# A change to a kernel

A Trainium2 kernel in raw Bass. Each change is traced through the code before it is run; then its result is given, and at the end why.

## The inputs

From the reference program:

~~~python
D_MODEL = 1024
BATCH = 1
SEQ = 256
DEPTH = 4
GRID_W = 64
CTX_LEN = 256
N_MIXERS = 3
N_A = (DEPTH + 2) // 3
N_B = (DEPTH + 1) // 3
N_C = DEPTH // 3
SSM_EXPAND = 2
SSM_D_INNER = SSM_EXPAND * D_MODEL
SSM_HEAD_DIM = 64
SSM_HEADS = SSM_D_INNER // SSM_HEAD_DIM
SSM_STATE = 128
SSM_GROUPS = 8
SSM_CONV = 5
SSM_CHUNK = 128
SSM_BC_DIM = SSM_GROUPS * SSM_STATE
SSM_CONV_DIM = SSM_D_INNER + 2 * SSM_BC_DIM
SSM_IN_DIM = SSM_D_INNER + SSM_CONV_DIM + 2 * SSM_HEADS
ATTN_HEADS = 16
ATTN_KV_HEADS = 4
ATTN_HEAD_DIM = 64
ATTN_WIDTH = ATTN_HEADS * ATTN_HEAD_DIM
ATTN_KV_WIDTH = ATTN_KV_HEADS * ATTN_HEAD_DIM
ATTN_IN_DIM = ATTN_WIDTH + 2 * ATTN_KV_WIDTH + ATTN_WIDTH
ATTN_Q_BLOCK = 128
ROPE_THETA = 10000.0
POOL_WIDTH = 2 * D_MODEL
POOL_WINDOWS = (2, 4, 8, 16)
POOL_GROUPS = len(POOL_WINDOWS)
POOL_GROUP_DIM = POOL_WIDTH // POOL_GROUPS
DEEPNORM_ALPHA = (2 * DEPTH) ** 0.25
DEEPNORM_BETA = (8 * DEPTH) ** -0.25
LN_EPS = 1e-5
RMS_EPS = 1e-6
F32 = jnp.float32
~~~

The reference program's inputs, by name, type and shape:

~~~text
x: float32 [1, 256, 1024]
c: float32 [1, 1024]
ctx: float32 [1, 256, 1024]
c_ctx: float32 [1024]
mod_w: float32 [4, 1024, 3072]
mod_b: float32 [4, 3072]
ln_g: float32 [4, 1024]
ln_b: float32 [4, 1024]
ssm_w_in: float32 [2, 1024, 6208]
ssm_conv_w: float32 [2, 5, 4096]
ssm_conv_b: float32 [2, 4096]
ssm_dt_bias: float32 [2, 2, 32]
ssm_a_log: float32 [2, 2, 32]
ssm_d: float32 [2, 32]
ssm_norm_g: float32 [2, 2048]
ssm_w_out: float32 [2, 2048, 1024]
attn_w_in: float32 [1, 1024, 2560]
attn_q_norm: float32 [1, 64]
attn_k_norm: float32 [1, 64]
attn_w_out: float32 [1, 1024, 1024]
pool_w_in: float32 [1, 1024, 4096]
pool_group_w: float32 [1, 4, 512, 512]
pool_scale: float32 [1, 2048]
pool_w_out: float32 [1, 2048, 1024]
~~~

## The kernel

This version passes the check below. Parts that the changes do not touch are left out, as marked.

~~~python
import math
def backbone(nc, ins, out, depth=4):
    import concourse.bass as bass
    from concourse import mybir
    from contextlib import ExitStack
    F32, F32R = mybir.dt.float32, mybir.dt.float32r
    ACT, ALU = mybir.ActivationFunctionType, mybir.AluOpType
    ds = bass.ds
    D = ins["x"].shape[2]
    KT = D // 128
    NT = 4
    TOK = NT * 128
    SEG = TOK // 2
    DI = ins["ssm_norm_g"].shape[1]
    HEADS = ins["ssm_d"].shape[1]
    GRP = 8
    HG = HEADS // GRP
    PH = DI // HEADS
    GW = HG * PH
    BCW = GRP * 128
    DEEP = 4
    ALPHA = float((2 * DEEP) ** 0.25)
    LN_EPS, RMS_EPS = 1e-5, 1e-6
    UNIT = 1024
    RS, WS = 4, 4
    NH, NKV, HD = 16, 4, 64
# ... lines 27 to 30 left out
    MOD_PIECES = 3 * D // 256
    MODS_AT = (0, 2, 4, 8, MOD_PIECES)
    ctx = ExitStack()
    def sb(name, shape, dt=F32, at=ctx):
        return at.enter_context(nc.sbuf_tensor(name, shape, dt))
    def sem(name):
        return ctx.enter_context(nc.semaphore(name))
    resid = sb("resid", [128, NT, D])
    h_hi = sb("h_hi", [128, KT, TOK], F32R)
    h_lo = sb("h_lo", [128, KT, TOK], F32R)
    raw = sb("raw", [128, RS, UNIT])
# ... lines 42 to 44 left out
    sqs = hf[:, :, :].rearrange("p (a k) n -> p a (k n)", a=2)
    mod_rows = sb("mod_rows", [128, 256])
    mod_col = sb("mod_col", [128, 2, 3 * KT, 2])
    ab = sb("ab", [128, 2, 2, KT])
    par = sb("par", [128, 5, 128])
    ident = sb("ident", [128, 128])
# ... lines 51 to 65 left out
    xc = sb("xc", [128, 4, TOK], at=mam)
    ys = sb("ys", [128, 16, TOK], at=mam)
# ... lines 68 to 72 left out
    BT = sb("BT", [128, NT, 128], at=mam)
    cb = sb("cb", [128, 2, NT, 128], at=mam)
    xw = sb("xw", [128, 3, 2, GW], at=mam)
    xcc = sb("xcc", [128, TOK], at=mam)
    Wa = sb("Wa", [128, 2, HG, 128], at=mam)
    Wb = sb("Wb", [128, 2, HG, 128], at=mam)
    Hs = sb("Hs", [128, 3, 2, GW], at=mam)
# ... lines 80 to 83 left out
    dtb_b = sb("dtb_b", [128, 2 * HEADS], at=mam)
# ... lines 85 to 88 left out
    kk = sb("kk", [128, NT, NKV, 2, HD], at=mam)
# ... lines 90 to 102 left out
    up = sb("up", [128, 2, 2, UW], at=mam)
# ... lines 104 to 111 left out
    rows = sb("rows", [128, 5, 128], at=mam)
# ... lines 113 to 115 left out
    bank = [ps[:, b, :] for b in range(8)]
    pair = [ps[:, 2 * n:2 * n + 2, :].rearrange("p b n -> p (b n)") for n in range(4)]
    cum_dram = nc.dram_tensor("cum_scratch", (2 * HEADS, TOK), F32, kind="Internal").ap()
    raw_full = [sem(f"raw_full{q}") for q in range(RS)]
# ... lines 120 to 125 stand in the diff
    class Tally:
        def __init__(self, s, n=0):
            self.sem, self.n = s, n
        def inc(self, instruction):
            instruction.then_inc(self.sem, 1)
            self.n += 1
            return self
        def wait(self, engine, back=0):
            engine.wait_ge(self.sem, self.n - back)
    def last_layer(L):
        return L == DEEP - 1
    def out_tiles(L):
        return [2, 3] if last_layer(L) else [0, 1, 2, 3]
    def chunks(L):
        return 8 if L % 3 == 1 else 16
# ... lines 141 to 151 left out
    def add(kind, *key):
        if key in W_PLACED:
            return
        mine = w_units if kind == "w" else m_units
        items.append((kind, len(mine), key))
        mine.append((key, len(items) - 1))
# ... lines 158 to 165 stand in the diff
            add("w", L, "dt", 0, 0)
            for i in range(GRP):
                add_piece("w", L, "x", i)
# ... lines 169 to 178 stand in the diff
            for g in range(NKV):
# ... lines 180 to 190 left out
        else:
            for g in range(4):
                for t in range(2):
                    add_piece("w", L, "u", (g, t))
                for t in range(2):
                    add_piece("w", L, "z", (g, t))
# ... lines 197 to 203 stand in the diff
        add_early(L, (0, 1, 2) if L % 3 == 1 else (2,))
    W_OF = {key: n for n, (key, _) in enumerate(w_units)}
    R_OF = {key: r for key, r in w_units}
    IS_EARLY = {(L, *key): u for L in EARLY for u, key in enumerate(EARLY[L])}
    ring = [key for key, _ in w_units if key not in IS_EARLY]
    RING_OF = {key: n for n, key in enumerate(ring)}
    M_OF = {key: n for n, (key, _) in enumerate(m_units)}
    MR_OF = {key: r for key, r in m_units}
    def w_in_view(w, c0, width, k0, k1):
        return w[:, ds(c0, width)].rearrange("(k p) n -> p k n", p=128)[:, k0:k1, :]
    def load_item(key, slot):
        dst = raw[:, slot, :]
        L, what, i, a = key
        j = L // 3
        d = dst.rearrange("p (k n) -> p k n", n=256)
        half = slice(4 * a, 4 * a + 4)
# ... lines 220 to 244 left out
    LOADS = []
    for r, (kind, n, key) in enumerate(items):
        LOADS.append((LOADS[r - RS] if r >= RS else 0) + 16 * len(load_item(key, 0)))
# ... lines 248 to 265 stand in the diff
            names = ("kv_p q_p g_p turn_p_ sc_p pt_p pv_p out_p acc_p tab_loaded"
# ... lines 267 to 270 left out
        for n in names:
            s[n] = sem(f"{n}{L}")
# ... lines 273 to 275 left out
        s["base"]["resid_d"] = 2 * sum(len(out_tiles(l + 1)) for l in range(L))
# ... lines 277 to 279 left out
    head = {"base": {n: 0 for n in NORM_COUNTS}}
    for n in HEAD_COUNTS:
        head[n] = norm_sems[n]
    def used(key):
        L, what, i, a = key
# ... lines 285 to 315 left out
    def act_split(act, *key, width=UNIT):
        r = R_OF[key]
        act.wait_ge(raw_full[r % RS], LOADS[r])
        w_place_free(act, key)
        act.activation(w_place(key)[0][:, 0:width], raw[:, r % RS, 0:width], ACT.Copy).then_inc(hi_done, 1)
    def dve_split(dve, *key, width=UNIT):
        r = R_OF[key]
        hi, lo = w_place(key)
        dve.wait_ge(raw_full[r % RS], LOADS[r])
        dve.wait_ge(hi_done, W_OF[key] + 1)
        dve.tensor_tensor(lo[:, 0:width], raw[:, r % RS, 0:width], hi[:, 0:width].bitcast(F32),
                          ALU.subtract).then_inc(lo_done, 1)
# ... lines 328 to 339 left out
    def act_split2(act, *key):
        for a in range(2):
            act_split(act, *key, a)
    def dve_split2(dve, *key):
        for a in range(2):
            dve_split(dve, *key, a)
# ... lines 346 to 348 left out
    def three_pass(pe, o, hi_s, lo_s, hi_m, lo_m, first, last):
        pe.matmul(o, hi_s, hi_m, start=first, stop=False)
        pe.matmul(o, hi_s, lo_m, start=False, stop=False)
        return pe.matmul(o, lo_s, hi_m, start=False, stop=last)
    def project(pe, o, key, t, done, t0=0, t1=TOK):
        for k in range(KT):
            if k % 4 == 0:
                hi, lo = pe_unit(pe, *key, k // 4)
# ... lines 357 to 359 left out
            if done is not None and ((t == 1 and k == KT // 2 - 1) or k == KT - 1):
                last.then_inc(done, 1)
    def mod_at(L, q):
# ... lines 363 to 374 stand in the diff
        if n:
            act.wait_ge(mod_turned, n)
        act.activation(mod_rows[:, :], bank[b][:, 0:256], ACT.Copy).then_inc(mod_rows_done, 1)
    def pe_mod_turn(pe, L, q, b, col=0):
        pe.wait_ge(mod_rows_done, mod_at(L, q) + 1)
        for t in range(2):
            last = pe.matmul(bank[b][:, col + 2 * t:col + 2 * t + 2], mod_rows[:, 128 * t:128 * t + 128], pick[:, :],
                             start=True, stop=True)
        last.then_inc(mod_turned, 1)
    def dve_mod_col(dve, L, q, b, col=0):
        dve.wait_ge(mod_turned, mod_at(L, q) + 1)
        bias = par[:, 0, 24 * L + 2 * q:24 * L + 2 * q + 2].unsqueeze(2).broadcast_to((128, 2, 2))
        dve.tensor_tensor(mod_col[:, L % 2, 2 * q:2 * q + 2, :],
                          bank[b][:, col:col + 4].rearrange("p (t s) -> p t s", s=2), bias,
                          ALU.add).then_inc(mod_done, 1)
# ... lines 390 to 399 left out
    def y_done(L, g, name):
        ops = y_ops(L)
        return len(ops) * g + ops.index(name) + 1
    def scan_jobs(L):
        return ([] if last_layer(L) else ["in01", "it01"]) + ["in23", "it2", "it3"]
# ... lines 405 to 412 stand in the diff
        return 6 * i - 2 + (k if i < GRP else k - 4)
    def proj_bank(i, k):
        return bank[proj_index(i, k) % 4]
    def proj_bank_free(eng, L, i, k):
        s = lay[L]
# ... lines 418 to 424 stand in the diff
            eng.wait_ge(s["tap_d"], 16 * j + 4 * kind + 4)
        else:
            eng.wait_ge(s["z_a"], 2 * (j - 1) + kind - 3)
    def c_of(g):
        return xcc[:, :] if g % 2 else xc[:, 3, :]
    def ssd_project(pe, L, i, k):
        s = lay[L]
# ... lines 432 to 438 stand in the diff
        s = lay[L]
        for t in range(3):
# ... lines 441 to 443 left out
            if g and last_layer(L):
                pe.wait_ge(s["h_d"], 5 * g)
# ... lines 446 to 500 left out
    def pe_scan_lat(pe, L, g):
        s = lay[L]
        pe.wait_ge(s["h_d"], 5 * g + 5)
# ... lines 504 to 509 left out
        pe_inter(pe, L, g, 7, (3, 2, 0), (3, 1, 1))
# ... lines 511 to 521 stand in the diff
            if i == 0:
# ... lines 523 to 530 left out
            if has_ssd:
# ... lines 532 to 552 stand in the diff
        ssd_project(pe, L, GRP, 4)
        pe_turn_inputs(pe, L, g)
        ssd_project(pe, L, GRP, 5)
        pe_turn_y(pe, L, g - 1)
# ... lines 557 to 574 stand in the diff
                             start=True, stop=True)
        last.then_inc(s["ss_p"], 1)
    def ssd_act_step(act, L, i):
        s = lay[L]
# ... lines 579 to 586 stand in the diff
                if i >= 2:
                    act.wait_ge(s["scan_p"], scan_done(L, i - 2, "it3"))
                dst, a = c_of(i), t0
            else:
                if g >= 0:
                    act.wait_ge(s["t1_p"], 4 * g + (4 if k == 2 else k + 1))
                dst, a = xc[:, k, :], 0
            what = "x" if k < 2 else "bc"
            act.wait_ge(s[what + "_p"], 3 * i + 1 + 2 * (k % 2))
            act.activation(dst[:, a:], proj_bank(i, k)[:, a:], ACT.Identity, scale=gp[:, i, 6 * k + 2:6 * k + 3],
                           bias=gp[:, i, 6 * k + 5:6 * k + 6]).then_inc(s["tap_a"], 1)
# ... lines 598 to 604 left out
        def turned():
            for t in range(3):
# ... lines 607 to 613 left out
                dst = xT[:, :, 128 * t:128 * t + 128] if t < 2 else BT[:, :, :]
                act.activation(dst, bank[4 + t].rearrange("p (c n) -> p c n", n=128),
                               ACT.Copy).then_inc(s["turned_a"], 1)
        def cb_dt(n):
# ... lines 618 to 621 left out
            for h in range(HG):
                last = act.activation(Wb[:, n % 2, h, :], cb[:, 1, c, :], ACT.Copy,
                                      scale=sg[:, g, 48 + 4 * c + h:49 + 4 * c + h])
# ... lines 625 to 630 left out
        def squares(o):
# ... lines 632 to 638 stand in the diff
            turned()
            cb_dt(0)
# ... lines 641 to 646 stand in the diff
                act_split(act, L, "out", c, 0)
            squares(g - 1)
# ... lines 649 to 654 stand in the diff
            return
        if i:
            act_split2(act, L, "bc", i)
        else:
            act.wait_ge(s["dt_d"], DT_D.index("gp") + 1)
# ... lines 660 to 672 left out
            squares(i - 2)
# ... lines 674 to 680 stand in the diff
            z_silu(g, 0)
# ... lines 682 to 686 left out
        else:
            act_split2(act, L, "z", i)
# ... lines 689 to 695 stand in the diff
        s = lay[L]
# ... lines 697 to 704 stand in the diff
        def taps(k):
# ... lines 706 to 708 left out
            for n, tap in enumerate((0, 1, 3, 4)):
                d = tap - 2
                lo, hi = max(0, -d), SEG - max(0, d)
# ... lines 712 to 749 left out
                T["h_d"].inc(dve.tensor_copy(Hs[:, 0, :, :], p))
# ... lines 751 to 753 left out
            T["h_d"].inc(dve.tensor_tensor(
                Hs[:, k, :, :].rearrange("p d (h q) -> p (d h) q", q=PH),
                Hs[:, k - 1, :, :].rearrange("p d (h q) -> p (d h) q", q=PH),
                by_head(e, (128, 8, PH)), ALU.mult))
            T["h_d"].wait(dve)
            T["h_d"].inc(dve.tensor_tensor(Hs[:, k, :, :], Hs[:, k, :, :], p, ALU.add))
# ... lines 760 to 764 left out
        flat = lambda c: y[:, c:c + 2, :].rearrange("p c n -> p (c n)")
# ... lines 766 to 784 left out
        if not has_in:
# ... lines 786 to 797 left out
            for c in range(4):
# ... lines 799 to 804 stand in the diff
                y_ctx(g)
# ... lines 806 to 811 stand in the diff
        if i >= 2:
# ... lines 813 to 834 left out
        taps(2)
# ... lines 836 to 842 stand in the diff
                weigh_steps(n)
# ... lines 844 to 846 left out
        else:
            dve_split2(dve, L, "z", i)
            for c in (0, 1):
                dve_split(dve, L, "out", c, 0)
# ... lines 851 to 857 stand in the diff
            if g:
                pool.wait_ge(s["scan_p"], scan_done(L, g - 1, "in01" if c < 2 else "in23"))
            for d in range(2):
                r0 = HEADS * d + HG * g
                src = cum_dram[r0:r0 + HG, 128 * c:128 * c + 128].partition_broadcast(128)
                pool.dma_start(cum_b[:, c, d, :, :], src).then_inc(s["cum_loaded"][c], 16)
    def ssd_pool_step(pool, L, g):
        s = lay[L]
        t0 = SEG if last_layer(L) else 0
        first, nc = first_chunk(L), n_chunks(L)
        if not g:
            if L:
# ... lines 870 to 876 stand in the diff
# ... lines 877 to 882 left out
            last.then_inc(s["xw_g"], 1)
# ... lines 884 to 910 left out
    def pool_squares(pool, L, o):
        s = lay[L]
# ... lines 913 to 936 stand in the diff
        dtA = t256(Wb, 2)
        for tt in range(NT):
# ... lines 939 to 950 left out
    DT_D = ["gp", "v", "nabs", "w", "r", "zero", "num", "den", "inv", "numu", "pos", "log1p", "dt", "dtA",
# ... lines 952 to 957 stand in the diff
        act.activation(t256(Wa, 1), t256(Wa, 1), ACT.Exp).then_inc(s["dt_a"], 1)
        act.wait_ge(s["dt_d"], DT_D.index("w") + 1)
        act.activation(t256(Wb, 0), t256(Wa, 2), ACT.Ln).then_inc(s["dt_a"], 1)
        act_split2(act, L, "bc", 0)
# ... lines 962 to 968 stand in the diff
        act.activation(t256(Wa, 1), bank[7][:, 0:256], ACT.Exp).then_inc(s["dt_a"], 1)
        act.activation(t256(Wa, 2), bank[5][:, 0:256], ACT.Exp).then_inc(s["dt_a"], 1)
    def ssd_dve_start(dve, L):
# ... lines 972 to 974 left out
        def op(name, instruction):
            assert DT_D[len(done)] == name
            done.append(name)
            instruction.then_inc(s["dt_d"], 1)
# ... lines 979 to 982 left out
        b4 = lambda ap: ap.unsqueeze(1).broadcast_to((128, NT, 2 * HEADS))
        q4 = lambda ap: ap.rearrange("p (c n) -> p c n", c=NT)
        for tap in range(6):
# ... lines 986 to 989 left out
            for t in range(2):
                dve.tensor_copy(gp[:, :, 6 * t + tap:6 * t + tap + 1],
# ... lines 992 to 1010 stand in the diff
        op("inv", dve.reciprocal(r, r))
        op("numu", dve.tensor_tensor(lnw, lnw, e, ALU.mult))
        op("pos", dve.tensor_scalar(v, v, 0.0, None, ALU.max))
        need("pos")
        op("log1p", dve.tensor_tensor(lnw, lnw, r, ALU.mult))
# ... lines 1016 to 1022 stand in the diff
            dve_resid(dve, L - 1, (2, 3))
        dve.wait_ge(s["cum_p"], 1)
# ... lines 1025 to 1031 stand in the diff
        def fill(o, src, c, d):
            q = src[:, 64 * c + HEADS * d:64 * c + HEADS * d + HEADS].rearrange("p (g h) -> p g h", h=HG)
# ... lines 1034 to 1053 left out
        for t, src in ((dtb_b, ins["ssm_dt_bias"][j]), (alog_b, ins["ssm_a_log"][j])):
# ... lines 1055 to 1066 left out
        t0 = SEG if last_layer(L) else 0
# ... lines 1068 to 1081 left out
        t0 = SEG if last_layer(L) else 0
        dve.wait_ge(s["yhi_a"], c + 1)
        hi = yhi_of(L, c)[:, t0:].bitcast(F32)
# ... lines 1085 to 1094 left out
        tiles, nk = out_tiles(L), chunks(L)
        hi, lo = pe_unit(pe, L, "out", c, 0)
        order = first_tiles(L) if c < 4 else list(range(len(tiles)))
# ... lines 1098 to 1101 left out
        for half in range(2):
# ... lines 1103 to 1141 left out
    def pe_begin(pe, L, part):
        s = lay[L]
        pe_tiles_ready(pe, L, 2)
        if L % 3 == 1:
            for tt in range(2):
                if part == 0:
                    tok_tile(pe, (0, 1), (L, "k", 0), tt, s["kv_p"])
                else:
                    tok_tile(pe, (2, 3), (L, "v", 0), tt, s["kv_p"])
        elif L % 3 == 2:
# ... lines 1152 to 1158 stand in the diff
    def act_out(act, L, c0=0):
# ... lines 1160 to 1164 left out
    def dve_out(dve, L, c0=0):
# ... lines 1166 to 1172 left out
    def pe_gate(pe, L):
        s = lay[L]
        pe.wait_ge(mod_done, MOD_PIECES * (L + 1))
        for n in range(gates(L)):
            st, half = (n // 2 if gates(L) == 4 else 1), n % 2
# ... lines 1178 to 1199 left out
        for n, tt in enumerate(out_tiles(L + 1)):
# ... lines 1201 to 1204 left out
        for n, tt in enumerate(out_tiles(L + 1)):
# ... lines 1206 to 1210 left out
    def resid_ready(eng, L):
        s = lay[L]
        eng.wait_ge(s["resid_d"], s["base"]["resid_d"] + 2 * len(out_tiles(L + 1)))
    hfs = (hf, hf1)
    def pe_turn(pe, s, n, tt, ready):
        pe.wait_ge(*ready)
        for half in range(2):
            for k in range(4):
# ... lines 1219 to 1245 stand in the diff
                dve.tensor_scalar(ab[:, 0, st, :], sc, 1.0, None, ALU.add)
                dve.tensor_copy(ab[:, 1, st, :], sh).then_inc(s["ab_d"], 1)
            else:
                dve.scalar_tensor_tensor(ab[:, 0, st, :], sc, 1.0, p_lng(L - 1), ALU.add, ALU.mult)
                dve.scalar_tensor_tensor(ab[:, 1, st, :], sc, 1.0, p_lnb(L - 1), ALU.add,
                                         ALU.mult).then_inc(s["ab_d"], 1)
                dve.wait_ge(s["ab_d"], s["base"]["ab_d"] + 2 * st + 1)
                dve.tensor_tensor(ab[:, 1, st, :], ab[:, 1, st, :], sh, ALU.add).then_inc(s["ab_d"], 1)
# ... lines 1254 to 1263 left out
        tiles = out_tiles(L)
# ... lines 1265 to 1334 left out
        for n, tt in enumerate(out_tiles(L)):
# ... lines 1336 to 1340 left out
        tiles = out_tiles(L)
# ... lines 1342 to 1353 left out
    SCALE = HD ** -0.5
# ... lines 1355 to 1374 left out
        hi, lo = pe_unit(pe, L, "g", g, a)
# ... lines 1376 to 1392 left out
        more = L + 1 < depth
# ... lines 1394 to 1487 left out
        for tt in range(2, NT):
            tok_tile(pe, (0, 1), (L, "k", 0), tt, s["kv_p"])
        for tt in range(2, NT):
            tok_tile(pe, (2, 3), (L, "v", 0), tt, s["kv_p"])
        for tt in range(NT):
# ... lines 1493 to 1496 left out
        for tt in range(NT):
# ... lines 1498 to 1523 left out
        more = L + 1 < depth
# ... lines 1525 to 1624 left out
        more = L + 1 < depth
# ... lines 1626 to 1765 left out
        more = L + 1 < depth
# ... lines 1767 to 1812 left out
        more = L + 1 < depth
# ... lines 1814 to 1859 left out
        more = L + 1 < depth
# ... lines 1861 to 1920 left out
    def pool_pool(pool, L):
        s = lay[L]
        region_free(pool, L)
        pool.dma_start(invc[:, :, :], ins["inv_count"].partition_broadcast(128)).then_inc(s["tab_loaded"], 16)
        pool.memset(up[:, :, :, :], 0.0).then_inc(s["pad_g"], 1)
# ... lines 1926 to 1935 stand in the diff
        sp.dma_start(out[0, 0:128, :], resid[:, 2, :]).then_inc(out_stored, 16)
        for a in range(2):
            c = slice(D // 2 * a, D // 2 * a + D // 2)
            sp.wait_ge(tail_d, 4 + 2 * a)
            sp.dma_start(out[0, 128:256, c], resid[:, 3, c]).then_inc(out_stored, 16)
        sp.wait_ge(out_stored, 48)
    @block.gpsimd
    def _(pool):
# ... lines 1944 to 1960 left out
        for L in range(depth):
# ... lines 1962 to 1973 left out
    def _(act):
        rowload = [(rows[0:24 * DEEP, 0, :], ins["mod_b"].rearrange("l (r n) -> (l r) n", n=128)),
# ... lines 1976 to 1980 left out
                   (rows[80:112, 1, :], ins["ssm_norm_g"].rearrange("l (r n) -> (l r) n", n=128))]
        for j in range(2):
# ... lines 1983 to 2014 stand in the diff
                act_gate(act, L)
# ... lines 2016 to 2021 left out
                pool_act(act, L)
# ... lines 2023 to 2039 stand in the diff
                for i in range(GRP + 1):
# ... lines 2041 to 2050 left out
                pool_dve(dve, L)
# ... lines 2052 to 2079 stand in the diff
                    stage_a(pe, L, 2)
                pe_sum_squares(pe, L)
                pe.wait_ge(s["rms_d"], s["base"]["rms_d"] + 1)
# ... lines 2083 to 2118 left out
~~~

## The check

Each version is built for the chip and then run in the instruction-level simulator with its race detector on. The run must end, and the outputs must be finite and agree with the reference within bounds. A version can fail by a data race, a semaphore race, a deadlock, NaN or inf, wrong values, a read of memory that it has not written, or a refusal by the build. The simulator fills memory that was never written with NaN and refuses most reads of bytes that still belong to an earlier tile.

## Change 1, to the kernel above

~~~diff
--- before.py
+++ after.py
@@ -120,6 +120,8 @@
     hi_done, lo_done = sem("hi_done"), sem("lo_done")
     mod_summed, mod_rows_done, mod_turned, mod_done = (
         sem("mod_summed"), sem("mod_rows_done"), sem("mod_turned"), sem("mod_done"))
+    head_full = [sem(f"head_full{q}") for q in range(4)]
+    c_loaded, hf_d = sem("c_loaded"), sem("hf_d")
     par_loaded, par_turned, par_done = sem("par_loaded"), sem("par_turned"), sem("par_done")
     const_done, in_loaded, out_stored = sem("const_done"), sem("in_loaded"), sem("out_stored")
     tail_d = sem("tail_d")
@@ -158,8 +160,11 @@
     def add_piece(kind, *key):
         for a in range(2):
             add(kind, *key, a)
-    for q in range(MOD_PIECES):
-        add_piece("m", 0, "mod", q)
+    HEAD_MODS = 2 * MOD_PIECES // 3
+    def step_mods(L, i):
+        todo = [(0, q) for q in range(HEAD_MODS, MOD_PIECES)] if L == 0 else []
+        todo += [(L + 1, q) for q in range(MOD_PIECES)] if L + 1 < depth else []
+        return todo[2 * i - 2:2 * i] if i else []
     for L in range(depth):
         more = L + 1 < depth
         if L % 3 == 0:
@@ -169,10 +174,14 @@
                 add_piece("w", L, "bc", i)
                 if i:
                     add_piece("w", L, "z", i - 1)
-                if i >= 2 and more:
-                    add_piece("m", L + 1, "mod", 2 * (i - 2))
-                    add_piece("m", L + 1, "mod", 2 * (i - 2) + 1)
+                for l, q in step_mods(L, i):
+                    add_piece("m", l, "mod", q)
             add_piece("w", L, "z", GRP - 1)
+            for a in range(2):
+                add("w", L, "out", 2 * a, 0)
+                add("w", L, "out", 2 * a + 1, 0)
+                for l, q in step_mods(L, GRP)[a:a + 1]:
+                    add_piece("m", l, "mod", q)
         elif L % 3 == 1:
             for what, i in (("k", 0), ("v", 0), ("q", 0), ("g", 0), ("q", 1), ("q", 2), ("g", 1)):
                 add_piece("w", L, what, i)
@@ -197,7 +206,7 @@
                 for q in range(3):
                     add_piece("m", L + 1, "mod", 3 * g + q) if more else None
                 add_piece("w", L, "gw", g)
-        for c in range(4 if L % 3 == 1 else 0, chunks(L)):
+        for c in range(0 if L % 3 == 2 else 4, chunks(L)):
             if c == 12:
                 add_early(L, (0, 1))
             add("w", L, "out", c, 0)
@@ -248,18 +257,18 @@
     SSD_PE = ("dt_p cum_p x_p bc_p z_p t1_p st_p scan_p yt_p ss_p out_p acc_p")
     SSD_ACT = ("dt_a turned_a tap_a silu_a exp_a cbdt_a sq_a yhi_a z_a")
     SSD_DVE = ("dt_d cbm_d tap_d seg_d w_d m_d h_d y_d g0_d ylo_d")
-    SSD_POOL = ("xw_g dx_g wa_g sq0_g sq_g")
+    SSD_POOL = ("xw_g dx_g wa_g sq_g")
     NORM_COUNTS = {"gate_p": 4, "gate_a": 4, "ln_loaded": 32, "u_d": 5, "xhat_d": 1, "rms_d": 1, "rms_g": 1,
                    "ab_d": 4, "stat_g": 1, "turn_p": 2, "hf_a": 2, "hhi_a": 1, "hlo_d": 1, "resid_d": 2}
     PER_TILE = ("u_d", "xhat_d", "stat_g", "turn_p", "hf_a", "hhi_a", "hlo_d", "resid_d")
-    HEAD_COUNTS = {"turn_p": 8, "hf_a": 8, "hhi_a": 4, "hlo_d": 4, "ab_d": 2}
+    HEAD_COUNTS = {"turn_p": 8, "hf_a": 4, "hhi_a": 4, "hlo_d": 4, "ab_d": 2}
     norm_sems = {n: sem(n) for n in NORM_COUNTS}
     lay = []
     for L in range(depth):
         s = {}
         if L % 3 == 0:
             names = " ".join((SSD_PE, SSD_ACT, SSD_DVE, SSD_POOL)).split()
-            s["cum_loaded"] = [sem(f"cum_loaded{L}_{c}") for c in range(NT)]
+            s["cum_loaded"] = {c: sem(f"cum_loaded{L}_{c}") for c in out_tiles(L)}
             s["cum_stored"] = sem(f"cum_stored{L}")
             s["dtpar_loaded"] = sem(f"dtpar_loaded{L}")
         elif L % 3 == 1:
@@ -363,12 +372,26 @@
         return MOD_PIECES * L + q
     def pe_mod_sum(pe, L, q, b):
         for a in range(2):
-            r = MR_OF[(L, "mod", q, a)]
-            pe.wait_ge(raw_full[r % RS], LOADS[r])
+            if L == 0 and q < HEAD_MODS:
+                pe.wait_ge(head_full[q // 2], 64)
+                w = head_place(2 * q + a)
+            else:
+                r = MR_OF[(L, "mod", q, a)]
+                pe.wait_ge(raw_full[r % RS], LOADS[r])
+                w = raw[:, r % RS, :]
             for j in range(4):
                 last = pe.matmul(bank[b][32 * j:32 * j + 32, 0:256], c_col[:, 4 * a + j, :],
-                                 raw[:, r % RS, 256 * j:256 * j + 256], start=a == 0, stop=a == 1)
+                                 w[:, 256 * j:256 * j + 256], start=a == 0, stop=a == 1)
             last.then_inc(mod_summed, 1)
+    def head_place(u):
+        flat = lambda t: t.rearrange("p c n -> p (c n)")
+        if u < 8:
+            return flat(ys[:, 2 * u:2 * u + 2, :])
+        return (flat(xc[:, 0:2, :]), flat(xc[:, 2:4, :]), flat(y[:, :, :]),
+                xw[:, 0:2, :, :].rearrange("p k d n -> p (k d n)"),
+                cb[:, :, :, :].rearrange("p a c n -> p (a c n)"), Wa[:, :, :, :].rearrange("p a h n -> p (a h n)"),
+                Wb[:, :, :, :].rearrange("p a h n -> p (a h n)"),
+                Hs[:, 0:2, :, :].rearrange("p k d n -> p (k d n)"))[u - 8]
     def act_mod_rows(act, L, q, b):
         n = mod_at(L, q)
         act.wait_ge(mod_summed, 2 * n + 2)
@@ -405,8 +428,6 @@
     def scan_done(L, g, name):
         jobs = scan_jobs(L)
         return len(jobs) * g + jobs.index(name) + 1
-    def has_mods(L, i):
-        return L + 1 < depth and 2 <= i < GRP
     def proj_index(i, k):
         if i == 0:
             return k
@@ -418,7 +439,7 @@
         n = proj_index(i, k) - 4
         if n < 0:
             if k == 3:
-                eng.wait_ge(s["dt_d"], DT_D.index("v") + 1)
+                eng.wait_ge(s["dt_a"], 1)
             return
         j, kind = (0, n) if n < 4 else divmod(n + 2, 6)
         if kind < 4:
@@ -432,7 +453,7 @@
         t0 = SEG if last_layer(L) and k >= 3 else 0
         what = ("x", "bc", "z")[k // 2]
         proj_bank_free(pe, L, i, k)
-        if L and i == 0 and k < 2:
+        if i == 0 and k < 2:
             t0 = SEG
         project(pe, proj_bank(i, k), (L, what, i if k < 4 else i - 1), k % 2, s[what + "_p"], t0)
     def pe_turn_inputs(pe, L, g):
@@ -511,11 +532,12 @@
     def ssd_pe_step(pe, L, i):
         s = lay[L]
         g = i - 1
-        mods = has_mods(L, i)
+        mods = step_mods(L, i)
         has_ssd = 1 <= i <= GRP
-        q = 2 * (i - 2)
         if i < GRP:
             ssd_project(pe, L, i, 0)
+            if i == 0:
+                pe_dt_turn(pe, L)
             if has_ssd:
                 pe_turn_inputs(pe, L, g)
             ssd_project(pe, L, i, 1)
@@ -532,21 +554,21 @@
                 pe_states(pe, L, g, 2)
             if mods:
                 pe.wait_ge(s["h_d"], 5 * g + 1)
-                pe_mod_sum(pe, L + 1, q, 6)
+                pe_mod_sum(pe, *mods[0], 6)
             if has_ssd:
                 ssd_project(pe, L, i, 4)
             if mods:
-                pe_mod_turn(pe, L + 1, q, 6, 256)
+                pe_mod_turn(pe, *mods[0], 6, 256)
             if has_ssd and not last_layer(L):
                 pe_scan_ctx(pe, L, g)
             if mods:
-                pe.wait_ge(mod_done, mod_at(L + 1, q) + 1)
-                pe_mod_sum(pe, L + 1, q + 1, 6)
+                pe.wait_ge(mod_done, mod_at(*mods[0]) + 1)
+                pe_mod_sum(pe, *mods[1], 6)
             if has_ssd:
                 ssd_project(pe, L, i, 5)
             if mods:
-                pe_mod_turn(pe, L + 1, q + 1, 6, 256)
-                pe.wait_ge(mod_done, mod_at(L + 1, q + 1) + 1)
+                pe_mod_turn(pe, *mods[1], 6, 256)
+                pe.wait_ge(mod_done, mod_at(*mods[1]) + 1)
             if has_ssd:
                 pe_scan_lat(pe, L, g)
             return
@@ -557,18 +579,29 @@
         pe_states(pe, L, g, 0)
         pe_states(pe, L, g, 1)
         pe_states(pe, L, g, 2)
+        if mods:
+            pe.wait_ge(s["h_d"], 5 * g + 1)
+            pe_mod_sum(pe, *mods[0], 6)
         if not last_layer(L):
             pe_scan_ctx(pe, L, g)
+        if mods:
+            pe_mod_turn(pe, *mods[0], 6, 256)
         stage_a(pe, L, 0)
+        if mods:
+            pe.wait_ge(mod_done, mod_at(*mods[0]) + 1)
+            pe_mod_sum(pe, *mods[1], 6)
         if not last_layer(L):
             stage_a(pe, L, 1)
+        if mods:
+            pe_mod_turn(pe, *mods[1], 6, 256)
+            pe.wait_ge(mod_done, mod_at(*mods[1]) + 1)
         pe_scan_lat(pe, L, g)
         if last_layer(L):
             stage_a(pe, L, 1)
         pe_turn_y(pe, L, g)
     def pe_sum_squares(pe, L):
         s = lay[L]
-        pe.wait_ge(s["sq_g"], 2 * GRP)
+        pe.wait_ge(s["sq_g"], 2 * GRP + 1)
         pe.wait_ge(s["g0_d"], 2 * GRP)
         for tt in out_tiles(L):
             last = pe.matmul(bank[6][:, tt:tt + 1], sqs[:, 1, 128 * tt:128 * tt + 128], ones[:, 0:1],
@@ -579,8 +612,7 @@
         g = i - 1
         t0 = SEG if last_layer(L) else 0
         has_in, has_ssd = i < GRP, 1 <= i <= GRP
-        mods = has_mods(L, i)
-        q = 2 * (i - 2)
+        mods = step_mods(L, i)
         first, nc = first_chunk(L), n_chunks(L)
         def first_tap(k):
             if k == 3:
@@ -632,7 +664,7 @@
             for t in range(2):
                 act.wait_ge(s["g0_d"], 2 * o + t + 1)
                 if 2 * o + t:
-                    act.wait_ge(s["sq_g"], 2 * o + t)
+                    act.wait_ge(s["sq_g"], 2 * o + t + 1)
                 act.activation(sqs[:, 0, t0:], ys[:, 2 * o + t, t0:], ACT.Square).then_inc(s["sq_a"], 1)
         if not has_in:
             z_silu(g, 0)
@@ -641,6 +673,8 @@
             cb_dt(1)
             z_silu(g, 1)
             exps((0, 1))
+            if mods:
+                act_mod_rows(act, *mods[0], 6)
             for c in range(4):
                 act_yhi(act, L, c)
             for c in (2, 3):
@@ -649,6 +683,8 @@
             exps(range(2, nc))
             for n in range(2, nc):
                 cb_dt(n)
+            if mods:
+                act_mod_rows(act, *mods[1], 6)
             for c in range(4, 12):
                 act_yhi(act, L, c)
             squares(g)
@@ -674,7 +710,7 @@
         if has_ssd:
             exps(range(nc))
         if mods:
-            act_mod_rows(act, L + 1, q, 6)
+            act_mod_rows(act, *mods[0], 6)
         first_tap(3)
         silu(2)
         if has_ssd:
@@ -689,7 +725,7 @@
             for c in (0, 1):
                 act_split(act, L, "out", c, 0)
         if mods:
-            act_mod_rows(act, L + 1, q + 1, 6)
+            act_mod_rows(act, *mods[1], 6)
         if has_ssd:
             z_silu(g, 1)
     def ssd_dve_step(dve, L, i, T):
@@ -697,8 +733,7 @@
         g = i - 1
         t0 = SEG if last_layer(L) else 0
         has_in, has_ssd = i < GRP, 1 <= i <= GRP
-        mods = has_mods(L, i)
-        q = 2 * (i - 2)
+        mods = step_mods(L, i)
         first, nc = first_chunk(L), n_chunks(L)
         def by_head(ap, shape):
             return ap.unsqueeze(len(shape) - 1).broadcast_to(shape)
@@ -799,6 +834,8 @@
                 dve_ylo(dve, L, c)
             for c in (2, 3):
                 dve_split(dve, L, "out", c, 0)
+            if mods:
+                dve_mod_col(dve, *mods[0], 6, 256)
             for n in range(2, nc):
                 decay(n)
             if not last_layer(L):
@@ -806,6 +843,8 @@
             for n in range(2, nc):
                 weigh_steps(n)
                 mix(n)
+            if mods:
+                dve_mod_col(dve, *mods[1], 6, 256)
             y_lat(g)
             gate(g)
             return
@@ -836,7 +875,7 @@
         if has_ssd:
             state(2)
         if mods:
-            dve_mod_col(dve, L + 1, q, 6, 256)
+            dve_mod_col(dve, *mods[0], 6, 256)
         taps(3)
         if has_ssd:
             for n in range(2, nc):
@@ -851,7 +890,7 @@
         if has_ssd and not last_layer(L):
             y_ctx(g)
         if mods:
-            dve_mod_col(dve, L + 1, q + 1, 6, 256)
+            dve_mod_col(dve, *mods[1], 6, 256)
     def ssd_pool_cum(pool, L, g, cs):
         s = lay[L]
         for c in cs:
@@ -870,7 +909,7 @@
                 resid_ready(pool, L - 1)
             ssd_pool_cum(pool, L, 0, range(first, NT))
             pool.wait_ge(s["dt_d"], DT_D.index("sg") + 1)
-            pool.memset(sqs[:, 1, :], 0.0).then_inc(s["sq0_g"], 1)
+            pool.memset(sqs[:, 1, :], 0.0).then_inc(s["sq_g"], 1)
         spread = lambda ap, n: ap.unsqueeze(2).broadcast_to((128, HG, n))
         def weighted(k):
             cs = ((0, 1), (1, 0), (2, 3))[k]
@@ -913,24 +952,28 @@
         t0 = SEG if last_layer(L) else 0
         for t in range(2):
             pool.wait_ge(s["sq_a"], 2 * o + t + 1)
-            if not o and not t:
-                pool.wait_ge(s["sq0_g"], 1)
-            else:
-                pool.wait_ge(s["sq_g"], 2 * o + t)
+            pool.wait_ge(s["sq_g"], 2 * o + t + 1)
             pool.tensor_tensor(sqs[:, 1, t0:], sqs[:, 1, t0:], sqs[:, 0, t0:], ALU.add).then_inc(s["sq_g"], 1)
     hd = lambda d: slice(HEADS * d, HEADS * d + HEADS)
     t256 = lambda buf, k: buf[:, :, :, :].rearrange("p a h n -> p (a h n)")[:, 256 * k:256 * k + 256]
-    def ssd_pe_dt(pe, L, tiles):
+    def ssd_pe_dt(pe, L, t0, t1):
         s = lay[L]
         hi, lo = pe_unit(pe, L, "dt", 0, 0)
-        for tt in tiles:
-            q = slice(128 * tt, 128 * tt + 128)
-            for k in range(KT):
-                c = slice(64 * k, 64 * k + 64)
-                last = three_pass(pe, bank[3][:, 64 * tt:64 * tt + 64], h_hi[:, k, q], h_lo[:, k, q],
-                                  hi[:, c], lo[:, c], k == 0, k == KT - 1)
-        if NT - 1 in tiles:
+        for k in range(KT):
+            c = slice(64 * k, 64 * k + 64)
+            last = three_pass(pe, bank[3][0:64, t0:t1], hi[:, c], lo[:, c], h_hi[:, k, t0:t1], h_lo[:, k, t0:t1],
+                              k == 0, k == KT - 1)
+        if t1 == TOK:
             last.then_inc(s["dt_p"], 1)
+    def dt_rows():
+        return y[0:64, 2:4, :].rearrange("p a n -> p (a n)")
+    def pe_dt_turn(pe, L):
+        s = lay[L]
+        pe.wait_ge(s["dt_a"], 1)
+        for tt in range(NT):
+            last = pe.transpose(bank[5][:, 64 * tt:64 * tt + 64], dt_rows()[:, 128 * tt:128 * tt + 128],
+                                ident[0:64, 0:64])
+        last.then_inc(s["dt_p"], 1)
     def ssd_pe_cum(pe, L):
         s = lay[L]
         pe.wait_ge(s["dt_d"], DT_D.index("dtA") + 1)
@@ -952,6 +995,8 @@
             "cum", "tailarg", "tail", "sg"]
     def ssd_act_start(act, L):
         s = lay[L]
+        act.wait_ge(s["dt_p"], 1)
+        act.activation(dt_rows(), bank[3][0:64, :], ACT.Copy).then_inc(s["dt_a"], 1)
         act.wait_ge(s["dtpar_loaded"], 48)
         act.activation(alog_b[:, :], alog_b[:, :], ACT.Exp).then_inc(s["dt_a"], 1)
         act.wait_ge(s["dt_d"], DT_D.index("nabs") + 1)
@@ -962,7 +1007,7 @@
         act.wait_ge(s["cum_p"], 1)
         ct = y[0:2 * HEADS, 0:2, :].rearrange("p a n -> p (a n)")
         act.activation(ct, bank[4][0:2 * HEADS, :], ACT.Copy).then_inc(s["dt_a"], 1)
-        act.wait_ge(s["dt_a"], 4)
+        act.wait_ge(s["dt_a"], 5)
         act.dma_start(cum_dram, ct).then_inc(s["cum_stored"], 16)
         act.wait_ge(s["dt_d"], DT_D.index("tailarg") + 1)
         act.activation(t256(Wa, 0), t256(Wa, 0), ACT.Exp).then_inc(s["dt_a"], 1)
@@ -992,19 +1037,19 @@
                                 col(0, 16).rearrange("p (g t) -> p g t", t=2)[:, :, t:t + 1])
                 last = dve.tensor_copy(gp[:, :, 12 + 6 * t + tap:13 + 6 * t + tap], col(16 + 8 * t, 8).unsqueeze(2))
         op("gp", last)
-        dve.wait_ge(s["dt_p"], 1)
+        dve.wait_ge(s["dt_p"], 2)
         dve.wait_ge(s["dtpar_loaded"], 48)
-        op("v", dve.tensor_tensor(q4(v), q4(bank[3][:, 0:256]), b4(dtb_b[:, :]), ALU.add))
+        op("v", dve.tensor_tensor(q4(v), q4(bank[5][:, 0:256]), b4(dtb_b[:, :]), ALU.add))
         need("v")
         op("nabs", dve.scalar_tensor_tensor(e, v, -1.0, v, ALU.mult, ALU.min))
-        dve.wait_ge(s["dt_a"], 2)
+        dve.wait_ge(s["dt_a"], 3)
         op("w", dve.tensor_scalar(w, e, 1.0, None, ALU.add))
         need("w")
         op("r", dve.tensor_scalar(r, w, -1.0, None, ALU.add))
         need("r")
         op("zero", dve.tensor_scalar(zero, r, 0.0, None, ALU.is_equal))
         need("zero")
-        dve.wait_ge(s["dt_a"], 3)
+        dve.wait_ge(s["dt_a"], 4)
         op("num", dve.tensor_tensor(lnw, lnw, zero, ALU.add))
         op("den", dve.tensor_tensor(r, r, zero, ALU.add))
         need("den")
@@ -1016,7 +1061,7 @@
         need("log1p")
         op("dt", dve.tensor_tensor(dt, v, lnw, ALU.add))
         need("dt")
-        dve.wait_ge(s["dt_a"], 3)
+        dve.wait_ge(s["dt_a"], 4)
         op("dtA", dve.scalar_tensor_tensor(q4(dtA), q4(dt), -1.0, b4(alog_b[:, :]), ALU.mult, ALU.mult))
         dve_split2(dve, L, "bc", 0)
         if L:
@@ -1025,7 +1070,7 @@
         op("cum", dve.tensor_copy(zero, bank[7][:, 0:256]))
         need("cum")
         op("tailarg", dve.tensor_tensor(v, bank[5][:, 0:256], zero, ALU.subtract))
-        dve.wait_ge(s["dt_a"], 7)
+        dve.wait_ge(s["dt_a"], 8)
         op("tail", dve.tensor_tensor(lnw, v, dt, ALU.mult))
         need("tail")
         cum, tail, ecum, etot = zero, lnw, e, w
@@ -1152,7 +1197,7 @@
             for t in (2 * part, 2 * part + 1):
                 project(pe, bank[t], (L, "u", (0, part)), t % 2, None, 0, SEG)
         elif part == 0:
-            ssd_pe_dt(pe, L, (0, 1))
+            ssd_pe_dt(pe, L, 0, SEG)
         else:
             for t in range(2):
                 project(pe, bank[t], (L, "x", 0), t, None, 0, SEG)
@@ -1219,27 +1264,51 @@
                 c = slice(512 * half + 128 * k, 512 * half + 128 * k + 128)
                 last = pe.transpose(bank[2 * n + half][:, 128 * k:128 * k + 128], resid[:, tt, c], ident[:, :])
             last.then_inc(s["turn_p"], 1)
-    def act_turned(act, s, n, tt):
+    def act_affine(act, s, n, tt, base):
         st = tt // 2
-        h = hfs[n % 2]
         for half in range(2):
             act.wait_ge(s["turn_p"], s["base"]["turn_p"] + 2 * n + half + 1)
             if n >= 2:
                 act.wait_ge(s["hlo_d"], s["base"]["hlo_d"] + n - 1)
             for k in range(4):
                 kk = 4 * half + k
-                last = act.activation(h[:, kk, :], bank[2 * n + half][:, 128 * k:128 * k + 128], ACT.Identity,
-                                      scale=ab[:, 0, st, kk:kk + 1], bias=ab[:, 1, st, kk:kk + 1])
+                last = act.activation(hfs[n % 2][:, kk, :], bank[2 * n + half][:, 128 * k:128 * k + 128],
+                                      ACT.Identity, scale=ab[:, 0, st, kk:kk + 1], bias=ab[:, 1, st, kk:kk + 1])
             last.then_inc(s["hf_a"], 1)
-        act.wait_ge(s["hf_a"], s["base"]["hf_a"] + 2 * n + 2)
-        act.activation(h_hi[:, :, 128 * tt:128 * tt + 128], h[:, :, :], ACT.Copy).then_inc(s["hhi_a"], 1)
+        act.wait_ge(s["hf_a"], base + 2)
+    def act_h_hi(act, s, n, tt):
+        act.activation(h_hi[:, :, 128 * tt:128 * tt + 128], hfs[n % 2][:, :, :], ACT.Copy).then_inc(s["hhi_a"], 1)
+    def act_turned(act, s, n, tt):
+        act_affine(act, s, n, tt, s["base"]["hf_a"] + 2 * n)
+        act_h_hi(act, s, n, tt)
+    def act_head_tiles(act):
+        for n in range(NT):
+            if n % 2:
+                act.wait_ge(hf_d, n + 1)
+            else:
+                act_affine(act, head, n, n, n)
+            act_h_hi(act, head, n, n)
+    def dve_head_tiles(dve):
+        for n in (1, 3):
+            for half in range(2):
+                dve.wait_ge(head["turn_p"], 2 * n + half + 1)
+                if n == 3:
+                    dve.wait_ge(head["hlo_d"], 2)
+                for k in range(4):
+                    kk = 4 * half + k
+                    last = dve.tensor_scalar(hfs[1][:, kk, :], bank[2 * n + half][:, 128 * k:128 * k + 128],
+                                             ab[:, 0, n // 2, kk:kk + 1], ab[:, 1, n // 2, kk:kk + 1],
+                                             ALU.mult, ALU.add)
+                last.then_inc(hf_d, 1)
+            dve_h_lo(dve, head, n - 1, n - 1)
+            dve_h_lo(dve, head, n, n)
     def dve_h_lo(dve, s, n, tt):
         dve.wait_ge(s["hhi_a"], s["base"]["hhi_a"] + n + 1)
         q = slice(128 * tt, 128 * tt + 128)
         dve.tensor_tensor(h_lo[:, :, q], hfs[n % 2][:, :, :], h_hi[:, :, q].bitcast(F32),
                           ALU.subtract).then_inc(s["hlo_d"], 1)
     def dve_ab(dve, s, L):
-        dve.wait_ge(mod_done, MOD_PIECES * (L + 1))
+        dve.wait_ge(mod_done, MOD_PIECES * L + HEAD_MODS)
         for st in range(2):
             sh, sc = mod_col[:, L % 2, 0:KT, st], mod_col[:, L % 2, KT:2 * KT, st]
             if L == 0:
@@ -1926,10 +1995,19 @@
     block = ctx.enter_context(nc.Block())
     @block.sync
     def _(sp):
+        def load_head(q):
+            for a in range(2):
+                d = head_place(2 * q + a).rearrange("p (k n) -> p k n", n=256)
+                sp.dma_start(d, w_in_view(ins["mod_w"][0], 256 * q, 256, 4 * a, 4 * a + 4)).then_inc(head_full[q // 2], 16)
+        for q in range(HEAD_MODS - 2):
+            load_head(q)
         for r, (kind, n, key) in enumerate(items):
+            if r == RS:
+                for q in range(HEAD_MODS - 2, HEAD_MODS):
+                    load_head(q)
             if r >= RS:
                 pk, pn, _ = items[r - RS]
-                sp.wait_ge(lo_done if pk == "w" else mod_summed, pn + 1)
+                sp.wait_ge(*((lo_done, pn + 1) if pk == "w" else (mod_summed, 2 * HEAD_MODS + pn + 1)))
             for dst, src in load_item(key, r % RS):
                 sp.dma_start(dst, src).then_inc(raw_full[r % RS], 16)
         sp.wait_ge(tail_d, 2)
@@ -1983,32 +2061,33 @@
             rowload += [(rows[:, 2 + j, :], ins["ssm_conv_w"][j][0:4].rearrange("k (r n) -> (k r) n", n=128)),
                         (rows[64 * j:64 * j + 32, 4, :], ins["ssm_conv_w"][j][4].rearrange("(r n) -> r n", n=128)),
                         (rows[64 * j + 32:64 * j + 64, 4, :], ins["ssm_conv_b"][j].rearrange("(r n) -> r n", n=128))]
-        for dst, src in rowload:
-            act.dma_start(dst, src).then_inc(par_loaded, 16)
+        for n, (dst, src) in enumerate(rowload):
+            act.dma_start(dst, src).then_inc(c_loaded if n < 3 else par_loaded, 16)
         for t in range(NT):
             src = (ins["ctx"] if t < 2 else ins["x"])[0, 128 * (t % 2):128 * (t % 2) + 128, :]
             act.dma_start(resid[:, t, :], src).then_inc(in_loaded, 16)
-        act.wait_ge(par_turned, 5)
-        for t, b in enumerate((4, 5, 6, 7, 4)):
-            if t < 4:
-                act.activation(par[:, t, :112 if t < 2 else 128], bank[b][:, 0:112 if t < 2 else 128], ACT.Copy).then_inc(par_done, 1)
-            else:
-                act.activation(par[:, 4, :], bank[4][:, 128:256], ACT.Copy).then_inc(par_done, 1)
-        act.wait_ge(par_done, 5)
+        act.wait_ge(par_turned, 1)
+        act.activation(par[:, 0, 0:112], bank[4][:, 0:112], ACT.Copy).then_inc(par_done, 1)
+        act.wait_ge(par_done, 1)
         act.wait_ge(const_done, 3)
         act.activation(c_col[:, :, 0:2].rearrange("p k s -> p s k"),
                        par[:, 0, 96:112].rearrange("p (s k) -> p s k", s=2), ACT.Silu).then_inc(par_done, 1)
-        for q in range(MOD_PIECES):
-            act_mod_rows(act, 0, q, q % 2)
+        for q in range(HEAD_MODS):
+            act_mod_rows(act, 0, q, 6 + q % 2)
+            if q == 3:
+                act.wait_ge(par_turned, 5)
+                for t in range(1, 5):
+                    n = 112 if t == 1 else 128
+                    act.activation(par[:, t, 0:n], bank[0][:, 128 * t - 128:128 * t - 128 + n],
+                                   ACT.Copy).then_inc(par_done, 1)
+            if q == 5:
+                act_split(act, 0, "dt", 0, 0, width=KT * 64)
+                act_split2(act, 0, "x", 0)
         act.wait_ge(head["ab_d"], head["base"]["ab_d"] + 2)
-        for n in range(NT):
-            act_turned(act, head, n, n)
+        act_head_tiles(act)
         for L in range(depth):
             s = lay[L]
             if L % 3 == 0:
-                if L == 0:
-                    act_split(act, L, "dt", 0, 0, width=KT * 64)
-                    act_split2(act, L, "x", 0)
                 ssd_act_start(act, L)
                 for i in range(GRP + 1):
                     ssd_act_step(act, L, i)
@@ -2023,17 +2102,18 @@
             act_norm(act, L)
     @block.vector
     def _(dve):
+        dve.wait_ge(par_done, 1)
+        for q in range(HEAD_MODS):
+            dve_mod_col(dve, 0, q, 4 + q % 2)
+            if q == 5:
+                dve_split(dve, 0, "dt", 0, 0, width=KT * 64)
+                dve_split2(dve, 0, "x", 0)
+        dve_ab(dve, head, 0)
+        dve.wait_ge(head["ab_d"], head["base"]["ab_d"] + 2)
+        dve_head_tiles(dve)
         dve.wait_ge(par_done, 6)
-        for q in range(MOD_PIECES):
-            dve_mod_col(dve, 0, q, 2 + q % 2)
-        dve_ab(dve, head, 0)
-        for n in range(NT):
-            dve_h_lo(dve, head, n, n)
         for L in range(depth):
             if L % 3 == 0:
-                if L == 0:
-                    dve_split(dve, L, "dt", 0, 0, width=KT * 64)
-                    dve_split2(dve, L, "x", 0)
                 ssd_dve_start(dve, L)
                 s = lay[L]
                 T = {k: Tally(s[k]) for k in ("tap_d", "seg_d", "w_d", "m_d", "h_d", "y_d")}
@@ -2052,28 +2132,36 @@
             dve_norm(dve, L)
     @block.tensor
     def _(pe):
-        pe.wait_ge(par_loaded, 16 * 13)
+        pe.wait_ge(c_loaded, 48)
         pe.wait_ge(const_done, 12)
-        for t, b in enumerate((4, 5, 6, 7, 4)):
-            n = 112 if t < 2 else 128
-            o = bank[b][:, 0:n] if t < 4 else bank[4][:, 128:256]
-            pe.transpose(o, rows[0:n, t, :], ident[0:n, 0:n]).then_inc(par_turned, 1)
-        pe.wait_ge(par_done, 6)
-        for q in range(MOD_PIECES + 1):
-            if q < MOD_PIECES:
-                pe_mod_sum(pe, 0, q, q % 2)
+        pe.transpose(bank[4][:, 0:112], rows[0:112, 0, :], ident[0:112, 0:112]).then_inc(par_turned, 1)
+        pe.wait_ge(par_done, 2)
+        for q in range(HEAD_MODS + 1):
+            if q < HEAD_MODS:
+                pe_mod_sum(pe, 0, q, 6 + q % 2)
             if q:
                 if q > 2:
                     pe.wait_ge(mod_done, q - 2)
-                pe_mod_turn(pe, 0, q - 1, 2 + (q - 1) % 2)
-        pe.wait_ge(in_loaded, 64)
-        for n in range(NT):
-            pe_turn(pe, head, n, n, (mod_done, MOD_PIECES))
+                pe_mod_turn(pe, 0, q - 1, 4 + (q - 1) % 2)
+            if q == 3:
+                pe.wait_ge(par_loaded, 16 * 10)
+                for t in range(1, 5):
+                    n = 112 if t == 1 else 128
+                    pe.transpose(bank[0][:, 128 * t - 128:128 * t - 128 + n], rows[0:n, t, :],
+                                 ident[0:n, 0:n]).then_inc(par_turned, 1)
+            if q == 5:
+                pe.wait_ge(in_loaded, 64)
+                pe_turn(pe, head, 0, 0, (par_done, 6))
+                pe_turn(pe, head, 1, 1, (par_done, 6))
+        pe_turn(pe, head, 2, 2, (mod_done, HEAD_MODS))
+        pe_turn(pe, head, 3, 3, (mod_done, HEAD_MODS))
+        pe_begin(pe, 0, 0)
+        pe_begin(pe, 0, 1)
         for L in range(depth):
             s = lay[L]
             pe_tiles_ready(pe, L, NT)
             if L % 3 == 0:
-                ssd_pe_dt(pe, L, (2, 3) if L else range(NT))
+                ssd_pe_dt(pe, L, SEG, TOK)
                 for i in range(GRP + 1):
                     ssd_pe_step(pe, L, i)
                 if not last_layer(L):
~~~

### Trace

1. Hunks in order.
   - Semaphores: adds `head_full[0..3]`, `c_loaded`, `hf_d`.
   - Items: `HEAD_MODS`, `step_mods`. `out` 0..3 are interleaved with mods for L%3==0, and the later `out` loop starts at 0 or 4.
   - Counts: `sq0_g` folds into `sq_g`, head `hf_a` becomes 4, `cum_loaded` becomes a dict.
   - `pe_mod_sum`, `head_place`: ys, xc, y, xw, cb, Wa, Wb, Hs hold mod weights.
   - Bank 3 wait changes from `v` to `dt_a`. x chunk 0 starts at SEG for L 0 also.
   - Step functions on three engines: mods at i=1..8, bank 6.
   - Squares counts shift by one.
   - dt: computed transposed in bank 3, copied to y[0:64,2:4], turned into bank 5. `dt_a` thresholds shift by one.
   - Head: `act_affine`, `act_head_tiles`, `dve_head_tiles`, `dve_ab` threshold.
   - SP: `load_head` and the slot wait. ACT, DVE and PE head loops are rebuilt.

2. Head loads. MOD_PIECES = 3*1024/256 = 12, so HEAD_MODS = 8, giving units 0..15. Each place must hold 1024 words. ys pair 2*512, xc pair 2*512, y 4*256, xw 2*2*256, cb 2*4*128, Wa and Wb 2*4*128, Hs 2*2*256: all are 1024. `head_full[q // 2]` collects two q times two DMAs, 64, and PE waits for the full 64. That respects the warning that partial DMA counts prove nothing.

3. Does the SP loop stall? Pieces 0..5 go first, then items 0..3, then pieces 6 and 7 at r==4, before the first slot wait. No wait stands in front of them. A later m item waits `2 * HEAD_MODS + pn + 1`. Head sums give 16 increments, then each half gives one in item order, so pn=0 needs 17. The count is exact.

4. `step_mods(0, i)`: todo is (0,8..11) then (1,0..11), 16 entries. i=1 takes (0,8),(0,9); i=3 takes (1,0),(1,1); i=8 takes (1,10),(1,11). `mod_at` runs 8..23 without a gap. L=3 has none. `dve_gate` users wait 12*(L+1), and pieces 8..11 are the gate. `dve_ab` reads columns 0..15, pieces 0..7, and waits 12L+8.

5. Head PE loop. Could a bank be rewritten under a reader? q=0 sums to bank 6, q=1 to 7, q=2 to 6 again. turn(0) at q=1 already waited `mod_rows_done` 1, so ACT has left bank 6. turn(2) at q=3 reuses bank 4 after `mod_done` 1. At q=8, turn(7) waits `mod_done` 6, whose DVE read of bank 5 was piece 5. The first transpose in bank 4 is read before `par_done` 1, and PE waits 2.

6. Parameter turns. PE at q=3: sum(3), turn(2), then four transposes in bank 0 columns 0..511. ACT at q=3 finishes rows(3), which needs `mod_summed` 8 and `mod_turned` 3, both issued before the transposes. It then waits `par_turned` 5 and raises `par_done` to 6. PE at q=5 turns tiles 0 and 1 in banks 0..3 after 6. No cycle. The old total was 13 row loads; 3 on `c_loaded` leaves 10, matching 48 and 160. Which three come first is left out beyond `mod_b`; the consumer needs rows 0..111 of rows[0].

7. Splits at q=5: ACT splits dt, x0a, x0b after rows(5). DVE splits after mod_col(5), which needs turn(5) at PE q=6; rows(5) precedes ACT's splits. Items 0..2 have unguarded slots. Closed.

8. Head tiles. ACT n=0: `hf_a` 2; n=2 base 2, wait 4. DVE n=1: `hf_d` 2, n=3: 4. ACT n=2 waits `hlo_d` 1 before reusing hf; DVE produces it after tile 1. DVE n=3 waits `hlo_d` 2 before reusing hf1. ACT h_hi(3) waits `hf_d` 4. Total `hf_a` is 4, as HEAD_COUNTS says. PE tiles 2 and 3 in banks 4..7 wait `mod_done` 8, so both ACT and DVE have left them. The DVE affine has one PSUM tensor input and two [P,1] fp32 scalars, legal.

9. dt path. pe_begin(0,0) writes bank 3 partitions 0..63, columns 0..255 with a complete group; columns 256..511 come later with their own start. The Trainium skill's PSUM page says `first_mm` clears bits, not data, and the first group has ended, so its sums stay. Tile 1's data in bank 3 was read by DVE before `pe_tiles_ready` for 2; that function's body is left out. ACT copies after `dt_p` 1, PE turns into bank 5 after `dt_a` 1 with a 64x64 identity, DVE reads after `dt_p` 2. The k=3 projection into bank 3 waits `dt_a` 1. The x banks 0 and 1 keep the ctx half from pe_begin, and step 0 fills from SEG.

10. `dt_a` order: rows 1, alog 2, Exp 3, Ln 4, ct 5, tail Exp 6, then 7, 8. DVE waits 3 before w, 4 before num and dtA, 8 before tail; ACT waits 5 before storing ct. ct is y[0:64,0:2] and dt rows are y[0:64,2:4], disjoint.

11. At L=3, does the dt row write hit layer 2 data sharing the region? PE reaches `dt_p` only after every tile is ready. ct in the same tensor was already written without waiting for the late residual work. The offsets of y[2:4] are left out, so this remains a small doubt.

12. Squares: memset makes `sq_g` 1. Pool add number m (from 0) waits m+1; ACT square m>0 waits m+1, meaning add m-1 is done. End value is 17, and PE waits 2*8+1.

13. Step 8 ring: z7a z7b out0 out1 m0a m0b out2 out3 m1a m1b. m0a needs z7a split; out2 needs out0; m1a needs m0a summed. PE: sum0, scan_ctx, turn0, stage 0, wait `mod_done`, sum1. ACT does rows0 before yhi and out 2,3; DVE does mod_col0 before decay(2). scan_ctx needs only chunks 0 and 1, prepared earlier as far as printed. ACT rows1 needs sum1, which needs mod_col0, ahead of decay(2) on DVE. No cycle. PE waits mod_done of mods[1] before scan_lat, and DVE mod_col1 precedes y_lat. Does scan_ctx touch bank 6? In ordinary steps it runs between turn0 and the `mod_done` wait, so a use of bank 6 there would already have clashed. stage_a's banks are left out.

14. Head DMAs against rows: both are `at=mam`, and whether rows overlays a head place depends on left-out allocation lines. If it did, SP's loads would race ACT's. Nothing printed shows an overlap. Later writers of ys, xc, Wa and others follow `dt_p` or projections, which follow all head sums on PE. `cum_loaded` keys are 2,3 in the last layer, and the loops start at `first`.

15. Weighing: counts, banks and ring order all close. The riskiest new access is the SP load of mod weights into SSD buffers before layer 0, closed on the reading side by `pe.wait_ge(head_full[q // 2], 64)` and for later writers by `dt_p`. Residual doubt is the overlay of rows, and y at L=3. The forecast is a pass; a failure would most likely be a data race.

Verdict before the run: it passes the check (chance of passing: 73 in 100).

### Result

The version passed the check. It also gave the right result on a Trainium2 chip.

## Why change 1 passed

A near version failed with a data race:

~~~text
RaceCondition: Single-core race (core 0)
WRITE(raw) without proper synchronization with prior op WRITE(raw) that updates raw_full3 to 80, but this WRITE only waited on raw_full3 >= 64. Both are SDMA packets (numbered per (queue, engine) ring, over the whole run, in the order their producers registered them): prior is packets on HWDGE queue of SP (qSPDynamicHW) engines 0,1,2,3,4,5,6,7,8,9,10,11,12,13,14,15 (#31 on engine 0); current is packets on HWDGE queue of SP (qSPDynamicHW) engines 0,1,2,3,4,5,6,7,8,9,10,11,12,13,14,15 (#35 on engine 0): same ring (engine 0), but no packet from #31 up to (not including) #35 carries DMB or WB, and [cut]
[cut]
~~~

From that version to this one:

~~~diff
--- before.py
+++ after.py
@@ -2008,5 +2008,5 @@
             if r >= RS:
                 pk, pn, _ = items[r - RS]
-                sp.wait_ge(lo_done if pk == "w" else mod_summed, pn + 1)
+                sp.wait_ge(*((lo_done, pn + 1) if pk == "w" else (mod_summed, 2 * HEAD_MODS + pn + 1)))
             for dst, src in load_item(key, r % RS):
                 sp.dma_start(dst, src).then_inc(raw_full[r % RS], 16)
~~~

The easiest place to break was the reuse of the four `raw` slots. Change 1 sends the first eight mod pieces past `raw`, yet `pe_mod_sum` still raises `mod_summed` twice for each. The count therefore stands at 16 before the first mod item in `items` is summed, and that item (pn = 0) raises it to 17. The passing wait, `2 * HEAD_MODS + pn + 1`, asks for 17.

The near version waited only for `pn + 1`, which is 1 here, and head sums already meet it. SP could then refill the slot before PE had read the load, or even before the load had landed. The message shows the second: a write to `raw` follows the write that takes `raw_full3` to 80, with only 64 waited on.

The pair is likely item 11, first half of mod (0, 8), and item 15, first half of x 2. If each half of a `bc` piece takes two DMAs and every other item so far takes one, slot 3 counts 32, 64, 80, and the SP ring numbers, counted from 0, come out as #31 and #35. The body of `load_item` is left out, so this rests on the match.

In the passing version PE waits on `raw_full` before it sums, so a count of 17 implies that item 11 has landed and been read. The ordering rule comes from the message. The DMA skill page also says that one queue does not order two DMAs.

The trace in hindsight. Step 3 decided it: "pn=0 needs 17" is the repaired line, and 16 head increments plus one recounts correctly. It tested the wait for a stall and for the exact count, but did not spell out that a lower count would allow an early refill. Step 3 is loose on who waits: "A later m item waits" should be the item, of either kind, that reuses the slot of an m item; item 15 here is a w item. Step 4 is unsupported in one name: "`dve_gate` users wait 12*(L+1)"; the printed wait stands in `pe_gate`, and `dve_gate` is not printed. The other recounted numbers hold. Steps 6, 9, 11, 13 and 14 rested partly on left-out lines: the first row loads, `pe_tiles_ready`, the place of `y`, the banks of `stage_a`, and whether `rows` overlays a head place. The simulator pass shows no race reported there in that run. The chip run separately gave the right result.

To carry over. When some producers leave a shared buffer ring but still increment the semaphore that frees its slots, recount every slot wait with their increments as an offset, and check that early increments alone cannot meet it.
